# A change to a kernel

A Trainium2 kernel in Tile. Each change is traced through the code before it is run; then its result is given, and at the end why.

## The inputs

From the reference program:

~~~python
D_MODEL = 2048
BATCH = 1
SEQ = 256
DEPTH = 2
CTX_LEN = 256
GRID_W = 64
CHUNK = 128
EPS = 1e-6
A_HEADS = 4
A_DIM = 128
A_WIDTH = A_HEADS * A_DIM
B_HEADS = 8
B_KV_HEADS = 2
HEAD_DIM = 128
B_GROUP = B_HEADS // B_KV_HEADS
B_WIDTH = B_HEADS * HEAD_DIM
B_KV_WIDTH = B_KV_HEADS * HEAD_DIM
WINDOW = 128
ROPE_THETA = 10000.0
ROPE_FREQS = HEAD_DIM // 4
C_GROUPS = 4
C_DIM = 128
C_WIDTH = C_GROUPS * C_DIM
MIX_WIDTH = A_WIDTH + B_WIDTH + C_WIDTH
SPLIT_SIZES = (A_WIDTH, A_WIDTH, A_WIDTH, B_WIDTH, B_KV_WIDTH, B_KV_WIDTH, B_WIDTH, C_WIDTH, C_WIDTH)
IN_COLS = 3 * A_WIDTH + 2 * B_WIDTH + 2 * B_KV_WIDTH + 2 * C_WIDTH
NEG_INF = -1e30
kernel_name = "hybrid_gmlp_swa_fnet_diffusion_trunk"
_drawn_inputs = setup_inputs
def setup_inputs(seed: int = 0) -> dict:
    key = jax.random.key(seed)
    ks = jax.random.split(key, 20)
    nrm = jax.random.normal
    f32 = jnp.float32
    return {
        "x": nrm(ks[0], (BATCH, SEQ, D_MODEL), f32),
        "c": nrm(ks[1], (BATCH, D_MODEL), f32),
        "ctx": nrm(ks[2], (BATCH, CTX_LEN, D_MODEL), f32),
        "c_ctx": nrm(ks[3], (D_MODEL,), f32),
        "w_mod": nrm(ks[4], (DEPTH, D_MODEL, 3 * D_MODEL), f32) * D_MODEL ** -0.5,
        "b_mod": nrm(ks[5], (DEPTH, 3 * D_MODEL), f32) * 0.01,
        "g_pre": 1.0 + 0.01 * nrm(ks[6], (DEPTH, D_MODEL), f32),
        "g_post": 1.0 + 0.01 * nrm(ks[7], (DEPTH, D_MODEL), f32),
        "w_in": nrm(ks[8], (DEPTH, D_MODEL, IN_COLS), f32) * D_MODEL ** -0.5,
        "w_out": nrm(ks[9], (DEPTH, MIX_WIDTH, D_MODEL), f32) * MIX_WIDTH ** -0.5,
        "g_sgu": 1.0 + 0.01 * nrm(ks[10], (DEPTH, A_WIDTH), f32),
        "w_sgu": nrm(ks[11], (DEPTH, A_HEADS, CHUNK, CHUNK), f32) * CHUNK ** -0.5,
        "b_sgu": nrm(ks[12], (DEPTH, A_HEADS, CHUNK), f32) * 0.01,
        "sink": nrm(ks[13], (DEPTH, B_HEADS), f32) * 0.5,
        "w_fourier": nrm(ks[14], (DEPTH, C_GROUPS, C_DIM, C_DIM), f32) * C_DIM ** -0.5,
        "b_fourier": nrm(ks[15], (DEPTH, C_GROUPS, C_DIM), f32) * 0.01,
    }
def setup_inputs(seed=0):
    import zlib
    import numpy as np
    out = dict(_drawn_inputs(seed))
    spreads = {}
    factors = {'b_mod': 3.051,
     'g_pre': 5.301,
     'g_post': 7.411,
     'g_sgu': 8.0,
     'b_sgu': 8.0,
     'sink': 8.0,
     'b_fourier': 8.0}
    for name, (base, spread) in spreads.items():
        noise = np.random.default_rng([zlib.crc32(name.encode()), seed]).standard_normal(out[name].shape)
        drawn = base * np.exp(spread * noise) if base else spread * noise
        out[name] = __import__('jax').numpy.asarray(drawn.astype(out[name].dtype))
    for name, factor in factors.items():
        out[name] = (out[name] * factor).astype(out[name].dtype)
    return out
~~~

## The kernel

This version passes the check below. Parts that the changes do not touch are left out, as marked.

~~~python
from contextlib import ExitStack
import concourse.bass as bass
import concourse.tile as tile
from concourse import mybir
from concourse._compat import with_exitstack
F32 = mybir.dt.float32
F32R = mybir.dt.float32r
BF16 = mybir.dt.bfloat16
AF = mybir.ActivationFunctionType
ALU = mybir.AluOpType
P = 128
D = 2048
KT = D // P
S = 256
T = 2 * S
EPS = 1e-6
SCALE = 128 ** -0.5
NEG = -1e30
ORDER = [0, 1, 2, 3, 12, 13, 14, 15, 4, 5, 6, 7, 8, 9, 10, 11]
PAIRS, ALONE = [0, 2, 4, 6], list(range(8, KT))
COL = dict(au=0, av=512, ag=1024, q=1536, k=2560, v=2816, bg=3072, cx=4096, cg=4608)
def units():
    u = []
    u += [("av", COL["av"], 512, 4 * i, 4) for i in range(4)]
    u += [("au01", COL["au"], 256, 8 * i, 8) for i in range(2)]
    u += [(f"au{h}", COL["au"] + 128 * h, 128, 0, 16) for h in (2, 3)]
    u += [(f"cx{h}", COL["cx"] + 128 * h, 128, 0, 16) for h in range(4)]
    u += [(f"ag{h}", COL["ag"] + 128 * h, 128, 0, 16) for h in range(4)]
    u += [(f"cg{h}", COL["cg"] + 128 * h, 128, 0, 16) for h in range(4)]
    u += [(f"k{h}", COL["k"] + 128 * h, 128, 0, 16) for h in range(2)]
    u += [("v", COL["v"], 256, 8 * i, 8) for i in range(2)]
    u += [(f"q{h}", COL["q"] + 128 * h, 128, 0, 16) for h in range(8)]
    u += [(f"bg{h}", COL["bg"] + 128 * h, 128, 0, 16) for h in range(8)]
    return u
UNITS = units()
UIDX = {}
for _i, _u in enumerate(UNITS):
    UIDX.setdefault(_u[0], []).append(_i)
CONST = [("ident", 128), ("sel", 2), ("selq", 32), ("cos", 256), ("sin", 256), ("cc", 128), ("sc", 128),
# ... lines 40 to 44 left out
NCONST = _o
NFIRST = 162
NKEEP = COFF["m0"][0]
VEC = [("bmod", 48), ("gpre", 16), ("gpost", 16), ("gsgu", 4), ("bf", 4)]
# ... lines 49 to 52 left out
NVEC = _o
@with_exitstack
def trunk_kernel(ctx: ExitStack, tc: tile.TileContext, xT, xhalf, cT, wss, wsl, wmod, win, wout0, wout1, const, vec, rows,
                 wmat, bs, sink, out):
    nc = tc.nc
    V, A, G, PE, DMA = nc.vector, nc.scalar, nc.gpsimd, nc.tensor, nc.sync
    pool = ctx.enter_context(tc.tile_pool(name="sb", bufs=1))
    psum = ctx.enter_context(tc.tile_pool(name="ps", bufs=1, space=bass.MemoryType.PSUM))
    W2K = 7
    cnt = [0]
    def sb(shape, dt, tag, bufs=1):
        cnt[0] += 1
        return pool.tile(shape, dt, tag=tag, bufs=bufs, name=f"{tag}_{cnt[0]}")
    def w2k(shape, dt=F32):
        return sb(shape, dt, "w2k", W2K)
    def mm_ps(name="mm"):
        cnt[0] += 1
        return psum.tile([P, 512], F32, tag="mm", bufs=6, name=f"ps_{name}_{cnt[0]}")
    def ms_ps(name="ms"):
        cnt[0] += 1
        return psum.tile([P, 512], F32, tag="ms", bufs=2, name=f"ps_{name}_{cnt[0]}")
    ct = sb([P, KT, 2], F32, "ct")
    DMA.dma_start(ct, cT)
    vecs = sb([P, 2, NVEC], F32, "vecs")
    DMA.dma_start(vecs, vec)
    cst = sb([P, NKEEP - P], F32, "cst")
    ones = sb([P, P], F32, "ones")
    V.memset(ones, 1.0)
    mhalf = sb([P, 4], F32, "mhalf")
    V.memset(mhalf, -0.5)
    zero4 = sb([P, 4], F32, "zero4")
    V.memset(zero4, 0.0)
    cs = sb([P, KT, 2], F32, "cs")
    A.activation(cs, ct, AF.Silu)
    cpad = sb([P, KT, 32], F32, "kt0")
    V.memset(cpad, 0.0)
    V.tensor_copy(cpad[:, :, 0:2], cs)
    class low:
        def __init__(self, n):
            self.n = n
        def __enter__(self):
            self.p = tc.cur_priority
            tc.cur_priority = self.p + self.n
        def __exit__(self, *a):
            tc.cur_priority = self.p
    def cc(name):
        o, w = COFF[name]
        return cst[:, o - P:o - P + w]
    def vc(l, name):
        o, w = VOFF[name]
        return vecs[:, l, o:o + w]
    identr = sb([P, P], F32R, "identr")
    ident = identr.bitcast(F32)
# ... lines 106 to 109 left out
    def mod_cols(l, cb, ps8):
# ... lines 111 to 115 left out
        else:
            dst = (gs[l] if what == 1 else gg0)[:, sl]
            g = vc(l, "gpre" if what == 1 else "gpost")[:, sl].unsqueeze(2).to_broadcast([P, 4, 2])
            V.scalar_tensor_tensor(out=dst, in0=ps8, scalar=1.0 if what == 1 else 0.0, in1=b,
                                   op0=ALU.add, op1=ALU.add)
            V.tensor_tensor(out=dst, in0=dst, in1=g, op=ALU.mult)
    def mod_start(k0, nk):
        ps = ms_ps("mod")
        n = 2 * P * nk
        for kg in range(4):
            src = wss[PAIRS.index(k0), kg] if nk == 2 else wsl[ALONE.index(k0), kg]
            if nk == 1:
                tags = (("mraw", "mraw", "macc", "vv"), ("mg", "mgl", "yo0 yo1", "yo2 yo3"))[k0 % 2][kg]
            else:
                tags = " ".join(f"{t}{8 + 2 * kg + i}" for i in range(2) for t in ("hh", "hl"))
            tags = tags.split()
            ws, step = [], 4 // len(tags)
            for kk, tag in zip(range(0, 4, step), tags):
                w = sb([P, step, n], F32, tag, 2 if tag == "mraw" else 1)
                DMA.dma_start(w, src[:, kk:kk + step])
                ws += [w[:, i] for i in range(step)]
            for kk in range(4):
                PE.matmul(ps[32 * kk:32 * kk + 32, 0:n], cpad[:, kg * 4 + kk], ws[kk], start=kg == 0,
                          stop=kg == 3, tile_position=(0, 32 * kk))
            if kg < 3:
                yield
        r = w2k([P, n])
        V.transpose(r, ps[:, 0:n])
        yield
        ps = ms_ps("modc")
        rv = r.rearrange("p (j q c) -> p j q c", q=4, c=32)
        for q in range(4):
            PE.matmul(ps[32 * q:32 * q + 32, 0:4 * nk], cc("selq"), rv[:, :, q, 0:2], start=True, stop=True,
                      tile_position=(0, 32 * q))
        v = ps[:, 0:4 * nk].rearrange("p (j s) -> p j s", s=2)
        sl = slice(k0, k0 + nk)
        bm = vc(0, "bmod")
        def wide(c):
            return c.unsqueeze(2).to_broadcast([P, nk, 2])
        V.scalar_tensor_tensor(out=gs[0][:, sl], in0=v[:, 0:nk], scalar=1.0, in1=wide(bm[:, 16 + k0:16 + k0 + nk]),
                               op0=ALU.add, op1=ALU.add)
        V.tensor_tensor(out=gs[0][:, sl], in0=gs[0][:, sl], in1=wide(vc(0, "gpre")[:, sl]), op=ALU.mult)
        V.tensor_tensor(out=sh[0][:, sl], in0=v[:, nk:2 * nk], in1=wide(bm[:, sl]), op=ALU.add)
    def mod_dve(l, cb, red):
        acc = sb([P, 2, 512], F32, "macc")
        for kg in range(4):
            for kk in range(4):
                if kk % 2 == 0:
                    w = sb([P, 2, 512], F32, "mraw", 2)
# ... lines 165 to 174 left out
        t = sb([P, 2, 512], F32, "mraw", 2)
# ... lines 176 to 186 left out
        ps = ms_ps("modc")
# ... lines 188 to 199 left out
                    w = sb([P, 2, 512], F32, "mraw", 2)
# ... lines 201 to 214 left out
        ps = ms_ps("gate")
        PE.matmul(ps, ones, g1[c], start=True, stop=True)
        V.tensor_tensor(out=g1[c], in0=r[0], in1=ps, op=ALU.add)
        V.tensor_tensor(out=g1[c], in0=g1[c], in1=r[1], op=ALU.mult)
    def mod_rest():
        yield from mod_four(0, range(8, 12))
        yield from mod_four(1, range(4, 8))
        yield from mod_four(1, range(0, 4))
        while "acc" not in state:
            yield
        yield from mod_gate1()
    state = {"ctx": [], "phase": "", "owed": 0.0}
    mods = mod_rest()
    LAG = 400
    YF = [5.0, 2.8], [6.0, 5.2]
    RATE = dict(au0=2, cx0=2.2, ag0=2.2, cg0=2.2, k0=2, v0=2, q0=1.8, bg0=2.2, out0=2.8,
                k1=2.5, v1=2.5, q1=1, bg1=0.3, out1=1.4)
    NEAR = [1] * 6 + [0] * 6 + [1, 2, 3]
    LOWC = 60
    YT = 3.0
    GATES = {4: 0}, {0: 1}, {0: 2, 14: 3}, {}
    YH = 2.0
    NX, LATE = 4, 6
    YX, YR, YC, YE = 1.0, 0.8, 1.5, 5.0
    YQ, YA, YB = [5.5, 6.0], [10.0, 8.0], [3.8, 4.0]
    def pace():
        state["owed"] += RATE.get(state["phase"], 0.0) / 2
        while state["owed"] >= 1:
            state["owed"] -= 1
            with low(LAG), tc.issue_after(W.last.ins):
                next(mods, None)
    class Later:
        def __init__(self):
            self.now, self.tasks = 0.0, []
        def add(self, gen, delay=0.0):
            self.tasks.append([self.now + delay, gen])
        def step(self, t):
            d = next(t[1], None)
            if d is None:
                self.tasks.remove(t)
            else:
                t[0] = max(t[0], self.now) + d
        def tick(self, dt):
            self.now += dt
            for t in list(self.tasks):
                if t[0] <= self.now:
                    self.step(t)
        def flush(self):
            while self.tasks:
                self.step(min(self.tasks, key=lambda t: t[0]))
    later = Later()
    HELD = 3
    NHI, NLO, NRAW = 4, 4, 3
    TAIL = [(("mraw", 2), ("mraw", 2)), (("macc", 1), ("ws bsb", 1)),
            (("yo8 yo9", 1), ("yo10 yo11", 1)), (("yo12 yo13", 1), ("yo14 yo15", 1))]
    BACK = 8
    class Stream:
        AHEAD = 3
        def __init__(self):
            self.src, self.out, self.pos, self.stop = [], [], 0, 0
            self.place, self.behind = {}, {}
            for l in range(2):
                def half(name, i, h):
                    return win[l, UIDX[name][i], h]
                for i in range(2):
                    self.src += [half("av", 2 * i, 0), half("au01", i, 0), half("av", 2 * i, 1),
                                 half("av", 2 * i + 1, 0), half("au01", i, 1), half("av", 2 * i + 1, 1)]
                for i, u in enumerate(UNITS):
                    if u[0] not in ("av", "au01"):
                        self.src += [win[l, i, 0], win[l, i, 1]]
                if l == 0:
                    self.src += [wout0[j, i] for j in range(KT) for i in range(2)]
                else:
                    self.src += [wout1[c, i] for c in range(4) for i in range(8)]
                if l == 0:
                    n = len(self.src) - 2 * HELD
                    self.place[n] = (("mraw", 2), ("mraw", 2))
                    self.place[n + 1] = (("macc", 1), ("mg", 1))
            for i, tags in enumerate(TAIL):
                self.place[len(self.src) - len(TAIL) + i] = tags
        def emit(self):
            tags = self.place.get(len(self.out), (("whi", NHI), ("wlo", NLO)))
            r = sb([P, 1024], F32, "raw", NRAW)
            DMA.dma_start(r, self.src[len(self.out)])
            hi, lo = ([sb([P, 1024 // len(t[0].split())], F32R, tag, t[1]) for tag in t[0].split()] for t in tags)
            with ExitStack() as after:
                for i in self.behind.get(len(self.out), ()):
                    after.enter_context(tc.issue_after(i.ins))
                n = 1024 // max(len(hi), len(lo))
                for i in range(0, 1024, n):
                    c = slice(i, i + n)
                    ph, pl = part((hi, lo), c)
                    A.copy(ph, r[:, c])
                    self.last = V.tensor_tensor(out=pl, in0=r[:, c], in1=ph.bitcast(F32), op=ALU.subtract)
            self.out.append((hi, lo))
        def fetch(self):
            while len(self.out) < min(self.pos + 1 + (NEAR[self.pos] if self.pos < len(NEAR) else self.AHEAD), self.stop or len(self.src)):
                self.emit()
        def next(self):
            self.fetch()
            pace()
            self.pos += 1
            return self.out[self.pos - 1]
    W = Stream()
    def mm3(ps, st, mv, start, stop):
        PE.matmul(ps, st[0], mv[0], start=start, stop=False)
        PE.matmul(ps, st[0], mv[1], start=False, stop=False)
        PE.matmul(ps, st[1], mv[0], start=False, stop=stop)
    def part(w, c):
        def of(t):
            if not isinstance(t, list):
                return t[:, c]
            n = t[0].shape[-1]
            return t[c.start // n][:, c.start % n:c.start % n + c.stop - c.start]
        return of(w[0]), of(w[1])
    split = {}
    def split_into(hi, lo, src):
        A.copy(hi, src)
        V.tensor_tensor(out=lo, in0=src, in1=hi.bitcast(F32), op=ALU.subtract)
        return hi, lo
    def split_of(src, tag):
        n = src.shape[-1]
        return split_into(sb([P, n], F32R, tag + "h"), sb([P, n], F32R, tag + "l"), src)
    def rstd_cols(sums, n, dim):
        t = sb([P, 4], F32, "rs_a", 2)
        V.tensor_scalar(out=t[:, :n], in0=sums, scalar1=1.0 / dim, scalar2=EPS, op0=ALU.mult, op1=ALU.add)
        r = sb([P, 4], F32, "rs_b", 2)
        G.tensor_tensor(out=r[:, :n], in0=t[:, :n], in1=mhalf[:, :n], op=ALU.pow)
        return r
    def rstd_diag(sums, n, dim):
        r = rstd_cols(sums, n, dim)
        dg = w2k([P, n, P])
        for j in range(n):
            V.tensor_scalar(out=dg[:, j], in0=ident, scalar1=r[:, j:j + 1], scalar2=None, op0=ALU.mult)
        return dg
    def col_sums(ps, q, n, start=True, stop=True):
        if start:
            PE.matmul(ps[:, 0:n], ones, zero4[:, 0:n], start=True, stop=False)
        for j in range(n):
            PE.matmul(ps[:, j:j + 1], q[:, j * P:(j + 1) * P], ones[:, 0:1], start=False, stop=stop and j == n - 1)
    def bcast(dg, n):
        ps = ms_ps("rb")
        PE.matmul(ps[:, 0:n * P], ones, dg.rearrange("p a b -> p (a b)"), start=True, stop=True)
        return ps
    yo = [None] * KT
    hh = [None] * KT
    hl = [None] * KT
    def new_h(k):
        hh[k] = sb([P, T], F32R, f"hh{k}")
        hl[k] = sb([P, T], F32R, f"hl{k}")
    def h_of(l, k, sl):
        if l == 0:
            return hh[k][:, sl], hl[k][:, sl]
        s, a = sl.start // S, sl.start % S
        t, b = (hh, hl)[s][k], a + sl.stop - sl.start
        return t[:, a:b], t[:, S + a:S + b]
    def make_h(l, k, rb, streams):
        t = w2k([P, T])
        for s in streams:
            sl = slice(s * S, (s + 1) * S)
            rsl = slice((s - streams[0]) * S, (s - streams[0] + 1) * S)
            V.scalar_tensor_tensor(out=t[:, sl], in0=yo[k][:, sl], scalar=gs[l][:, k, s:s + 1],
                                   in1=rb[:, rsl], op0=ALU.mult, op1=ALU.mult)
        for s in streams:
            sl = slice(s * S, (s + 1) * S)
            first = A.activation(h_of(l, k, sl)[0], t[:, sl], AF.Identity, bias=sh[l][:, k, s:s + 1])
        for s in streams:
            sl = slice(s * S, (s + 1) * S)
            hi, lo = h_of(l, k, sl)
            last = V.scalar_tensor_tensor(out=lo, in0=t[:, sl], scalar=sh[l][:, k, s:s + 1],
                                          in1=hi.bitcast(F32), op0=ALU.add, op1=ALU.subtract)
        return first, last
    def add_sq(acc, src, sl, first):
        if first:
            A.activation(acc[:, sl], src, AF.Square)
        else:
            q = w2k([P, T])
            A.activation(q[:, sl], src, AF.Square)
            V.tensor_tensor(out=acc[:, sl], in0=acc[:, sl], in1=q[:, sl], op=ALU.add)
    FULL, LAT, CTX = slice(0, T), slice(0, S), slice(S, T)
    PASS = 0.648 / T
    def tunit(n, sl=None):
        sl = slice(0, n) if sl is None else sl
        ps = mm_ps("t")
        for k in range(KT):
            if k % 8 == 0:
                w = W.next()
            c = slice((k % 8) * P, (k % 8 + 1) * P)
            mm3(ps[:, sl], part(w, c), (hh[k][:, sl], hl[k][:, sl]), k == 0, k == KT - 1)
            later.tick(PASS * n)
        return ps
    def mm2(ps, w, h, k):
        PE.matmul(ps, w[0], h, start=k == 0, stop=False)
        PE.matmul(ps[:, 0:S], w[1], h[:, 0:S], start=False, stop=k == KT - 1)
    def joined(ps):
        t = sb([P, S], F32, "join", 2)
        A.copy(t, ps[:, S:T])
        V.tensor_tensor(out=t, in0=t, in1=ps[:, 0:S], op=ALU.add)
        return t
    def tunit1(streams):
        pss = [mm_ps("t") for _ in streams]
        for k in range(KT):
            if k % 8 == 0:
                w = W.next()
            for s, ps in zip(streams, pss):
                mm2(ps, part(w, slice((k % 8) * P, (k % 8 + 1) * P)), (hh, hl)[s][k], k)
                later.tick(PASS * S)
        return [joined(ps) for ps in pss]
    def hold_unit(ws, sl):
        ps = mm_ps("t")
        for k in range(KT):
            c = slice((k % 8) * P, (k % 8 + 1) * P)
            mm3(ps[:, sl], part(ws[k // 8], c), (hh[k][:, sl], hl[k][:, sl]), k == 0, k == KT - 1)
            later.tick(PASS * (sl.stop - sl.start))
        return ps
    blocks = [(k, 2) for k in PAIRS] + [(k, 1) for k in ALONE]
    def layer(l):
        last = l == 1
        n = S if last else T
        nt = n // P
        ysl = (lambda k: y1[k] if k < 4 else yo[k][:, S:T]) if last else (lambda k: yo[k])
        y1 = {}
        if last:
            a = sb([P, 4, 256], F32, "macc")
            c = [sb([P, 2, S], F32, f"kt{j}") for j in range(2)]
            for j in range(4):
                y1[j], y1[12 + j] = a[:, j], c[j // 2][:, j % 2]
        ytmp = (lambda k: y1.get(k)) if last else ysl
        av = [mm_ps("av") for _ in range(nt)]
        au = [mm_ps("au") for _ in range(2)]
        def start_av(k, ts):
            c = slice((k % 2) * 512, (k % 2 + 1) * 512)
            for t in ts:
                sl = slice(t * P, (t + 1) * P)
                mm3(av[t], h_of(l, k, sl), part(avw, c), k == 0, k == KT - 1)
        def start_au(k):
            for j in range(2):
                c = slice((k % 4) * 256 + j * P, (k % 4) * 256 + (j + 1) * P)
                if last:
                    mm2(au[j], part(auw, c), hh[k], k)
                else:
                    mm3(au[j], part(auw, c), (hh[k], hl[k]), k == 0, k == KT - 1)
            later.tick(PASS * 512 * nt + PASS * n * 2)
        for i, (k0, nk) in enumerate(blocks):
            mod = mod_start(*blocks[i + 1]) if l == 0 and i + 1 < len(blocks) else iter(())
            def step():
                next(mod, None)
            for k in range(k0, k0 + nk):
                made = prep_h(l, k)
            if l == 1 and i == 0:
                W.behind = {len(W.out): made, len(W.out) + 1: made}
                with tc.issue_after(made[0].ins), tc.issue_after(made[1].ins):
                    state["late"]()
            if k0 % 2 == 0:
                avw = W.next()
            if k0 % 4 == 0:
                auw = W.next()
            for _ in range(2 if nk == 2 else 4):
                step()
            start_av(k0, range(nt))
            if nk == 2:
                start_au(k0)
                step()
                step()
                start_av(k0 + 1, range(nt // 2))
            step()
            if nk == 2:
                start_av(k0 + 1, range(nt // 2, nt))
            start_au(k0 + nk - 1)
        if l == 0:
            for k in range(KT):
                yo[k] = sb([P, T], F32, f"yo{k}")
            DMA.dma_start(cst[:, NFIRST - P:], const[:, NFIRST:NKEEP])
            with low(LOWC):
                for name in ("m0", "ct", "nst"):
                    o, w = COFF[name]
                    raw = w2k([P, w])
                    DMA.dma_start(raw, const[:, o:o + w])
                    if w == P:
# ... lines 494 to 501 left out
        bsb = sb([P, 4, P], F32, "bsb")
        DMA.dma_start(bsb, bs[l][None].to_broadcast([P, 4, P]))
        skb = sb([P, 8], F32, "skb")
        DMA.dma_start(skb, sink[l][None].to_broadcast([P, 8]))
        nskb = sb([P, 8], F32, "nskb")
        V.tensor_scalar(out=nskb, in0=skb, scalar1=-1.0, scalar2=None, op0=ALU.mult)
        def branch_a():
            vt = [w2k([P, 512]) for _ in range(nt)]
            ss = sb([P, 4], F32, "ss")
            for j in range(2):
                A.activation(ytmp(j), joined(au[j]) if last else au[j], AF.Gelu_apprx_tanh)
            for t in range(nt):
                A.activation(vt[t], av[t], AF.Gelu_apprx_tanh)
            for t in range(nt):
                A.activation(av[t], vt[t], AF.Square, accum_out=ss[:, t:t + 1])
            r = rstd_cols(ss[:, 0:nt], nt, 512)
            for t in range(nt):
                V.tensor_scalar(out=vt[t], in0=vt[t], scalar1=r[:, t:t + 1], scalar2=None, op0=ALU.mult)
            yield 12.0 if l == 0 else 7.0
            for h in range(4):
                ps = ms_ps("mix")
                for t in range(nt):
                    PE.matmul(ps[:, t * P:(t + 1) * P], vt[t][:, h * P:(h + 1) * P], ws[:, h], start=True, stop=True)
                m = w2k([P, nt, P])
                V.scalar_tensor_tensor(out=m, in0=ps[:, 0:n].rearrange("p (t q) -> p t q", q=P),
                                       scalar=vc(l, "gsgu")[:, h:h + 1],
                                       in1=bsb[:, h].unsqueeze(1).to_broadcast([P, nt, P]),
                                       op0=ALU.mult, op1=ALU.add)
                V.tensor_tensor(out=ytmp(h), in0=ytmp(h), in1=m.rearrange("p t q -> p (t q)"), op=ALU.mult)
                yield (12.0 if h == 1 else 2.0) if l == 0 else (7.0 if h == 1 else 2.0)
        mg = sb([P, 4, 2, P], F32R, "mg"), sb([P, 4, 2, P], F32R, "mgl")
        def fourier_mats():
            for j, nm in enumerate(("cc", "sc")):
                ps = ms_ps("mg")
                PE.matmul(ps, cc(nm), wf.rearrange("p g d -> p (g d)"), start=True, stop=True)
                split_into(mg[0][:, :, j], mg[1][:, :, j], ps.rearrange("p (g d) -> p g d", d=P))
            yield 0.0
        def fourier(g, ps):
            e = w2k([P, n // S, 2, P])
            p2 = ps[:, 0:n].rearrange("p (s t) -> p s t", t=S)
            A.copy(e[:, :, :, 0:1], ps[:, 0:n].rearrange("p (s j t) -> p s j t", j=2, t=P)[:, :, :, 0:1])
# ... lines 543 to 562 left out
            A.activation(ytmp(12 + g), z[:, 0:n], AF.Identity, bias=vc(l, "bf")[:, g:g + 1])
        def rope(hi, lo, ps, ctx=None):
            if ctx is None and hi.shape[-1] > S:
                ctx = ps[:, S:T]
# ... lines 567 to 578 left out
        kt, vv = [], None
        rots, nrot = [], [0]
        def attention(h, ps):
# ... lines 582 to 623 left out
            o, pts = None, []
            def pv(half):
                for j in range(2):
                    kk = 2 * half + j
# ... lines 628 to 647 left out
        def gate(k, ps):
            assert not last or k < 4 or k in state["ctx"]
            th = w2k([P, n])
            A.activation(th, ps[:, 0:n], AF.Tanh, scale=0.5)
            V.scalar_tensor_tensor(out=th, in0=th, scalar=1.0, in1=ps[:, 0:n], op0=ALU.add, op1=ALU.mult)
            V.scalar_tensor_tensor(out=ysl(k), in0=th, scalar=0.5, in1=ysl(k) if 4 <= k < 12 else ytmp(k), op0=ALU.mult, op1=ALU.mult)
        later.add(branch_a())
        later.add(fourier_mats(), 3.0)
        later.tick(0.0)
        state["phase"] = f"au{l}"
        for h in (2, 3):
            ps = tunit1([0])[0] if last else tunit(n)
            A.activation(ytmp(h), ps[:, 0:n], AF.Gelu_apprx_tanh)
        after_start(l)
        state["phase"] = f"cx{l}"
        for g in range(4):
            ps = tunit1([0])[0] if last else tunit(n)
            later.add(fourier(g, ps))
            later.tick(0.0)
# ... lines 667 to 676 left out
        r = sb([P, 4, S], F32, "mgl")
# ... lines 678 to 684 left out
        vv = sb([P, 1024], F32R, "vv"), sb([P, 1024], F32R, "mg")
# ... lines 686 to 707 left out
        src = [ysl(k) for k in range(KT)]
        for i, k in enumerate(ORDER):
            new_h(i)
            A.copy(hh[i][:, 0:n], src[k])
            V.tensor_tensor(out=hl[i][:, 0:n], in0=src[k], in1=hh[i][:, 0:n].bitcast(F32), op=ALU.subtract)
    def o_evac(j, ps, o, acc, streams, first):
        for s in streams:
            sl = slice(s * S, (s + 1) * S)
# ... lines 716 to 718 left out
    def out_proj():
        acc = sb([P, T], F32, "acc")
        state["phase"] = "out0"
        for j in range(KT - HELD):
            ps = tunit(T)
            yo[j] = sb([P, T], F32, f"yo{j}")
            o_evac(j, ps, yo[j], acc, [0, 1], j == 0)
        held = []
        W.stop = len(W.src) // 2
        state["phase"] = ""
        for j in range(KT - HELD, KT):
            held.append([W.next(), W.next()])
            ps = hold_unit(held[-1], LAT)
            yo[j] = sb([P, T], F32, f"yo{j}")
            o_evac(j, ps, yo[j], acc, [0], False)
        later.add(boundary(acc), 1.0)
        for j in range(KT - HELD, KT):
            ps = hold_unit(held[j - KT + HELD], CTX)
            if j < KT - 1:
                with low(200):
                    o_evac(j, ps, yo[j], acc, [1], False)
        state["late"] = lambda: o_evac(KT - 1, ps, yo[KT - 1], acc, [1], False)
        W.stop = 0
        later.flush()
        return acc
    def finish():
# ... lines 745 to 758 left out
        sums = sb([P, 2, 4], F32, "sums")
# ... lines 760 to 765 left out
        def evac(c, t, ps):
# ... lines 767 to 770 left out
            if c == 2:
                V.tensor_reduce(out=tot[:, t:t + 1], in_=sums[:, t, 0:3], axis=mybir.AxisListType.X, op=ALU.add)
                V.tensor_scalar(out=tot[:, t:t + 1], in0=tot[:, t:t + 1], scalar1=1.0 / D, scalar2=EPS,
                                op0=ALU.mult, op1=ALU.add)
        def close(t, ps):
            ms, r = (sb([P, 1], F32, t, 2) for t in ("rs_a", "rs_b"))
            V.tensor_scalar(out=ms, in0=sums[:, t, 3:4], scalar1=1.0 / D, scalar2=tot[:, t:t + 1], op0=ALU.mult,
                            op1=ALU.add)
            G.tensor_tensor(out=r, in0=ms, in1=mhalf[:, 0:1], op=ALU.pow)
            V.tensor_tensor(out=gy[3, t], in0=ps, in1=g1[3], op=ALU.mult)
            for c, i, n in ((0, 0, 256), (0, 256, 256), (1, 0, 512), (3, 0, 512), (2, 0, 512)):
                sl = slice(i, i + n)
                o = gy[c, t][:, sl]
                if c == 3:
                    A.activation(o, o, AF.Copy, scale=r)
                    G.tensor_tensor(out=o, in0=o, in1=x1[c, t], op=ALU.add)
                else:
                    V.scalar_tensor_tensor(out=o, in0=o, scalar=r, in1=x1[c, t][:, sl], op0=ALU.mult, op1=ALU.add)
                DMA.dma_start(out[t * P:(t + 1) * P, c * 512 + i:c * 512 + i + n], o)
        for c in range(4):
# ... lines 791 to 807 left out
            evac(c, 1, pss[1])
        close(1, pss[1])
    rbs = {}
    def rms_of(s, acc, wait):
        ps = ms_ps("rs")
        col_sums(ps, acc, 2)
        dg = rstd_diag(ps[:, 0:2], 2, D)
        yield wait
        return bcast(dg, 2)[:, 0:S]
    def boundary(acc):
        x0s = []
        def load():
            x0s.append(sb([P, 4, S], F32, "raw", NRAW))
            DMA.dma_start(x0s[-1], xhalf[0, len(x0s) - 1])
        for _ in range(2):
            load()
        r0 = yield from rms_of(0, acc[:, LAT], 2.2)
        cs_ps = mm_ps("rs2")
        pend = []
        for k in range(KT):
            if k in (4, 8):
                load()
            V.tensor_tensor(out=yo[k][:, LAT], in0=yo[k][:, LAT], in1=r0, op=ALU.mult)
            (G if k % 2 else V).tensor_tensor(out=yo[k][:, LAT], in0=yo[k][:, LAT], in1=x0s[k // 4][:, k % 4],
                                              op=ALU.add)
            q = w2k([P, S])
            A.activation(q, yo[k][:, LAT], AF.Square)
            pend.append(q)
            if k % NX == NX - 1:
                yield YX
                for i, q in enumerate(pend):
                    kk = k + 1 - len(pend) + i
                    c = slice(32 * (kk % 4), 32 * (kk % 4) + 32)
                    PE.matmul(cs_ps[c, 0:S], ones[:, 0:32], q, start=kk < 4, stop=kk >= KT - 4,
                              tile_position=(0, 32 * (kk % 4)))
                pend = []
        row = w2k([P, S])
        V.tensor_copy(row, cs_ps[:, 0:S])
        yield YR
        ps = ms_ps("rs")
        for j in range(2):
            PE.matmul(ps[:, j:j + 1], row[:, j * P:(j + 1) * P], cc("sel")[:, 0:1], start=True, stop=True)
        dg = rstd_diag(ps[:, 0:2], 2, D)
        yield 2.4
        rb = bcast(dg, 2)
        r = sb([P, S], F32, "rbs", 2)
        V.tensor_copy(r, rb[:, 0:S])
        rbs[0] = r
    def boundary_ctx(acc):
        r = sb([P, S], F32, "rbs", 2)
        r0 = yield from rms_of(1, acc[:, CTX], 3.2)
        A.copy(r, r0)
        acc1 = acc[:, CTX]
        for k in range(KT + LATE):
            if k < KT:
                V.tensor_tensor(out=yo[k][:, CTX], in0=yo[k][:, CTX], in1=r, op=ALU.mult)
                G.dma_start(yo[k][:, CTX], xhalf[1, k // 4][:, k % 4], accum_op=ALU.add)
            i = k - LATE
            if i >= 0:
                q = w2k([P, S]) if i else acc1
                A.activation(q, yo[i][:, CTX], AF.Square)
                if i:
                    V.tensor_tensor(out=acc1, in0=acc1, in1=q, op=ALU.add)
            if k % 2:
                yield YC
        yield YE
        r0 = yield from rms_of(1, acc1, 4.0)
        r = sb([P, S], F32, "rbs", 2)
        V.tensor_copy(r, r0)
        for i, k in enumerate([12, 13, 14, 15] + list(range(12))):
            make_h(1, k, r, [1])
            state["ctx"].append(k)
            if i % 2:
                yield YH
    LOWB = 100
    def lowered(gen):
        while True:
            with low(LOWB):
                d = next(gen, None)
            if d is None:
                return
            yield d
    def after_start(l):
        if l == 1:
            later.add(lowered(boundary_ctx(state["acc"])))
    def prep_h(l, k):
        new_h(k)
        if l == 0:
            return make_h(0, k, rb0, [0, 1])
        return make_h(1, k, rbs[0], [0])
    with tc.manual_schedule(engines={mybir.EngineType.PE}):
        raw = w2k([P, NFIRST])
        DMA.dma_start(raw, const[:, 0:NFIRST])
        A.copy(identr, raw[:, 0:P])
        A.copy(cst[:, 0:NFIRST - P], raw[:, P:])
        for k in range(KT):
            yo[k] = sb([P, T], F32, f"yo{k}")
            DMA.dma_start(yo[k], xT[k])
        acc0 = sb([P, T], F32, "acc")
        for k in range(KT):
            add_sq(acc0, yo[k], FULL, k == 0)
        m = mod_start(*blocks[0])
        next(m)
        ps = ms_ps("rs")
        col_sums(ps, acc0, 4)
        dg = rstd_diag(ps[:, 0:4], 4, D)
        next(m)
        rb = bcast(dg, 4)
        rb0 = w2k([P, T])
        V.tensor_copy(rb0, rb)
        next(m)
        W.emit()
        W.emit()
        list(m)
        layer(0)
        state["acc"] = out_proj()
        layer(1)
        finish()
def _consts():
    import numpy as np
    f = np.float32
    t, d = np.arange(S), np.arange(P)
# ... lines 930 to 932 left out
    axis, half, fr = d // 64, (d // 32) % 2, d % 32
# ... lines 934 to 942 left out
    sel = np.stack([d % 32 == 0, d % 32 == 1], 1)
# ... lines 944 to 947 left out
def kernel(x, c, ctx, c_ctx, w_mod, b_mod, g_pre, g_post, w_in, w_out, g_sgu, w_sgu, b_sgu, sink,
# ... lines 949 to 954 left out
    A = np.ascontiguousarray
# ... lines 956 to 984 left out
    ins, args = {}, []
    for name, a in arrays.items():
        ins[f"in_{name}_dram"] = a
        args.append(nc.dram_tensor(f"in_{name}_dram", a.shape, _mybir.dt.from_np(a.dtype), kind="ExternalInput").ap())
    args.append(nc.dram_tensor("out_0_dram", (S, D), _mybir.dt.from_np(np.dtype("float32")),
# ... lines 990 to 996 left out
~~~

## The check

Each version is built for the chip and then run in the instruction-level simulator with its race detector on. The run must end, and the outputs must be finite and agree with the reference within bounds. A version can fail by a data race, a semaphore race, a deadlock, NaN or inf, wrong values, a read of memory that it has not written, or a refusal by the build. The simulator fills memory that was never written with NaN and refuses most reads of bytes that still belong to an earlier tile. Tile gives a tile its slot at its first write; tiles of one tag take their slots in the order in which the code first writes them, while other ready work may be reordered; a deadlock over slots is found when the kernel is built. The race detector takes semaphore waits and drains, with what follows from them, as order. Queue order serves between TensorE's matmuls and transposes, except in the row-tile case below; on another engine it does not order a compute instruction's write after an earlier compute instruction's read, whatever the distance. It also counts as data races, when nothing orders them, two engines on one PSUM bank and 32-partition quadrant, reads included; two matmuls from different row tiles of one tiling mode into one bank and quadrant; and two Pool instructions in which different Q7 cores both read or both write the same 16 partitions, the cores being counted from each operand's start partition. A wait on an engine's compute instruction covers its earlier compute instructions. Most reads of SBUF or PSUM bytes last written under another tensor's name are refused, padding included.

## Change 1, to the kernel above

~~~diff
--- before.py
+++ after.py
@@ -17,7 +17,7 @@
 SCALE = 128 ** -0.5
 NEG = -1e30
 ORDER = [0, 1, 2, 3, 12, 13, 14, 15, 4, 5, 6, 7, 8, 9, 10, 11]
-PAIRS, ALONE = [0, 2, 4, 6], list(range(8, KT))
+PAIRS, ALONE = [0], list(range(KT))
 COL = dict(au=0, av=512, ag=1024, q=1536, k=2560, v=2816, bg=3072, cx=4096, cg=4608)
 def units():
     u = []
@@ -71,10 +71,9 @@
     def ms_ps(name="ms"):
         cnt[0] += 1
         return psum.tile([P, 512], F32, tag="ms", bufs=2, name=f"ps_{name}_{cnt[0]}")
+    yo = [sb([P, T], F32, f"yo{k}") for k in range(KT)]
     ct = sb([P, KT, 2], F32, "ct")
-    DMA.dma_start(ct, cT)
     vecs = sb([P, 2, NVEC], F32, "vecs")
-    DMA.dma_start(vecs, vec)
     cst = sb([P, NKEEP - P], F32, "cst")
     ones = sb([P, P], F32, "ones")
     V.memset(ones, 1.0)
@@ -83,10 +82,8 @@
     zero4 = sb([P, 4], F32, "zero4")
     V.memset(zero4, 0.0)
     cs = sb([P, KT, 2], F32, "cs")
-    A.activation(cs, ct, AF.Silu)
     cpad = sb([P, KT, 32], F32, "kt0")
     V.memset(cpad, 0.0)
-    V.tensor_copy(cpad[:, :, 0:2], cs)
     class low:
         def __init__(self, n):
             self.n = n
@@ -125,7 +122,8 @@
         for kg in range(4):
             src = wss[PAIRS.index(k0), kg] if nk == 2 else wsl[ALONE.index(k0), kg]
             if nk == 1:
-                tags = (("mraw", "mraw", "macc", "vv"), ("mg", "mgl", "yo0 yo1", "yo2 yo3"))[k0 % 2][kg]
+                odd = ("hh14 hl14", "hh15 hl15") if k0 < 8 else ("yo0 yo1", "yo2 yo3")
+                tags = (("mraw", "mraw", "macc", "vv"), ("mg", "mgl") + odd)[k0 % 2][kg]
             else:
                 tags = " ".join(f"{t}{8 + 2 * kg + i}" for i in range(2) for t in ("hh", "hl"))
             tags = tags.split()
@@ -229,7 +227,10 @@
     YF = [5.0, 2.8], [6.0, 5.2]
     RATE = dict(au0=2, cx0=2.2, ag0=2.2, cg0=2.2, k0=2, v0=2, q0=1.8, bg0=2.2, out0=2.8,
                 k1=2.5, v1=2.5, q1=1, bg1=0.3, out1=1.4)
-    NEAR = [1] * 6 + [0] * 6 + [1, 2, 3]
+    NEAR = [0] * 14 + [1, 2, 3]
+    LOADS = [1, 1, 1, 2, 1, 1, 1, 1, 1, 0, 2, 0, 1, 0, 0, 0]
+    SPLITS = [1, 1, 1, 2, 0, 1, 0, 2, 1, 1, 0, 2, 0, 1, 0, 0]
+    NEXT = 9
     LOWC = 60
     YT = 3.0
     GATES = {4: 0}, {0: 1}, {0: 2, 14: 3}, {}
@@ -267,20 +268,26 @@
     NHI, NLO, NRAW = 4, 4, 3
     TAIL = [(("mraw", 2), ("mraw", 2)), (("macc", 1), ("ws bsb", 1)),
             (("yo8 yo9", 1), ("yo10 yo11", 1)), (("yo12 yo13", 1), ("yo14 yo15", 1))]
+    AU2 = [(("hh12 hl12", 1), ("hh13 hl13", 1)), (("yo4 yo5", 1), ("yo6 yo7", 1))]
     BACK = 8
     class Stream:
         AHEAD = 3
         def __init__(self):
             self.src, self.out, self.pos, self.stop = [], [], 0, 0
+            self.raws = []
             self.place, self.behind = {}, {}
             for l in range(2):
                 def half(name, i, h):
                     return win[l, UIDX[name][i], h]
                 for i in range(2):
-                    self.src += [half("av", 2 * i, 0), half("au01", i, 0), half("av", 2 * i, 1),
-                                 half("av", 2 * i + 1, 0), half("au01", i, 1), half("av", 2 * i + 1, 1)]
+                    a = [half("av", 2 * i, 0), half("au01", i, 0), half("av", 2 * i, 1),
+                         half("av", 2 * i + 1, 0), half("au01", i, 1), half("av", 2 * i + 1, 1)]
+                    if l == 0:
+                        a.insert(3 - i, half("au2", 0, i))
+                        self.place[len(self.src) + 3 - i] = AU2[i]
+                    self.src += a
                 for i, u in enumerate(UNITS):
-                    if u[0] not in ("av", "au01"):
+                    if u[0] not in ("av", "au01") + ("au2",) * (l == 0):
                         self.src += [win[l, i, 0], win[l, i, 1]]
                 if l == 0:
                     self.src += [wout0[j, i] for j in range(KT) for i in range(2)]
@@ -292,21 +299,32 @@
                     self.place[n + 1] = (("macc", 1), ("mg", 1))
             for i, tags in enumerate(TAIL):
                 self.place[len(self.src) - len(TAIL) + i] = tags
+        def load(self):
+            r = sb([P, 1024], F32, "raw", NRAW)
+            DMA.dma_start(r, self.src[len(self.raws)])
+            self.raws.append(r)
+        def emitting(self, cut=1024):
+            if len(self.raws) == len(self.out):
+                self.load()
+            n = len(self.out)
+            r = self.raws[n]
+            tags = self.place.get(n, (("whi", NHI), ("wlo", NLO)))
+            hi, lo = ([sb([P, 1024 // len(t[0].split())], F32R, tag, t[1]) for tag in t[0].split()] for t in tags)
+            self.out.append((hi, lo))
+            cut = min(cut, 1024 // max(len(hi), len(lo)))
+            for i in range(0, 1024, cut):
+                c = slice(i, i + cut)
+                ph, pl = part((hi, lo), c)
+                with ExitStack() as after:
+                    for i in self.behind.get(n, ()):
+                        after.enter_context(tc.issue_after(i.ins))
+                    A.copy(ph, r[:, c])
+                yield
+                self.last = V.tensor_tensor(out=pl, in0=r[:, c], in1=ph.bitcast(F32), op=ALU.subtract)
+                yield
         def emit(self):
-            tags = self.place.get(len(self.out), (("whi", NHI), ("wlo", NLO)))
-            r = sb([P, 1024], F32, "raw", NRAW)
-            DMA.dma_start(r, self.src[len(self.out)])
-            hi, lo = ([sb([P, 1024 // len(t[0].split())], F32R, tag, t[1]) for tag in t[0].split()] for t in tags)
-            with ExitStack() as after:
-                for i in self.behind.get(len(self.out), ()):
-                    after.enter_context(tc.issue_after(i.ins))
-                n = 1024 // max(len(hi), len(lo))
-                for i in range(0, 1024, n):
-                    c = slice(i, i + n)
-                    ph, pl = part((hi, lo), c)
-                    A.copy(ph, r[:, c])
-                    self.last = V.tensor_tensor(out=pl, in0=r[:, c], in1=ph.bitcast(F32), op=ALU.subtract)
-            self.out.append((hi, lo))
+            for _ in self.emitting():
+                pass
         def fetch(self):
             while len(self.out) < min(self.pos + 1 + (NEAR[self.pos] if self.pos < len(NEAR) else self.AHEAD), self.stop or len(self.src)):
                 self.emit()
@@ -341,22 +359,20 @@
         r = sb([P, 4], F32, "rs_b", 2)
         G.tensor_tensor(out=r[:, :n], in0=t[:, :n], in1=mhalf[:, :n], op=ALU.pow)
         return r
-    def rstd_diag(sums, n, dim):
-        r = rstd_cols(sums, n, dim)
-        dg = w2k([P, n, P])
-        for j in range(n):
-            V.tensor_scalar(out=dg[:, j], in0=ident, scalar1=r[:, j:j + 1], scalar2=None, op0=ALU.mult)
-        return dg
     def col_sums(ps, q, n, start=True, stop=True):
         if start:
             PE.matmul(ps[:, 0:n], ones, zero4[:, 0:n], start=True, stop=False)
         for j in range(n):
             PE.matmul(ps[:, j:j + 1], q[:, j * P:(j + 1) * P], ones[:, 0:1], start=False, stop=stop and j == n - 1)
-    def bcast(dg, n):
+    wz = sb([P, T], BF16, "join", 2)
+    def warm(ps, n):
+        for _ in range(n):
+            PE.matmul(ps, wz[:, 0:P], wz, start=True, stop=True)
+    def bcast(r, n):
         ps = ms_ps("rb")
-        PE.matmul(ps[:, 0:n * P], ones, dg.rearrange("p a b -> p (a b)"), start=True, stop=True)
+        for j in range(n):
+            PE.matmul(ps[:, j * P:(j + 1) * P], r[:, j:j + 1].to_broadcast([P, P]), ident, start=True, stop=True)
         return ps
-    yo = [None] * KT
     hh = [None] * KT
     hl = [None] * KT
     def new_h(k):
@@ -368,7 +384,9 @@
         s, a = sl.start // S, sl.start % S
         t, b = (hh, hl)[s][k], a + sl.stop - sl.start
         return t[:, a:b], t[:, S + a:S + b]
-    def make_h(l, k, rb, streams):
+    def make_h(l, k, rb, streams, between=()):
+        if streams[0] == 0:
+            new_h(k)
         t = w2k([P, T])
         for s in streams:
             sl = slice(s * S, (s + 1) * S)
@@ -378,6 +396,7 @@
         for s in streams:
             sl = slice(s * S, (s + 1) * S)
             first = A.activation(h_of(l, k, sl)[0], t[:, sl], AF.Identity, bias=sh[l][:, k, s:s + 1])
+        next(iter(between), None)
         for s in streams:
             sl = slice(s * S, (s + 1) * S)
             hi, lo = h_of(l, k, sl)
@@ -427,7 +446,7 @@
             mm3(ps[:, sl], part(ws[k // 8], c), (hh[k][:, sl], hl[k][:, sl]), k == 0, k == KT - 1)
             later.tick(PASS * (sl.stop - sl.start))
         return ps
-    blocks = [(k, 2) for k in PAIRS] + [(k, 1) for k in ALONE]
+    blocks = [(k, 2) for k in range(0, 8, 2)] + [(k, 1) for k in range(8, KT)]
     def layer(l):
         last = l == 1
         n = S if last else T
@@ -441,45 +460,93 @@
                 y1[j], y1[12 + j] = a[:, j], c[j // 2][:, j % 2]
         ytmp = (lambda k: y1.get(k)) if last else ysl
         av = [mm_ps("av") for _ in range(nt)]
-        au = [mm_ps("au") for _ in range(2)]
+        au = [mm_ps("au") for _ in range(2)] + [ms_ps("au") for _ in range(1 - l)]
+        ws_ = {}
+        def take(k, which=(0,)):
+            for i in which:
+                if k % (2, 4, 8)[i] == 0:
+                    ws_[i] = W.next()
         def start_av(k, ts):
+            avw = ws_[0]
             c = slice((k % 2) * 512, (k % 2 + 1) * 512)
             for t in ts:
                 sl = slice(t * P, (t + 1) * P)
                 mm3(av[t], h_of(l, k, sl), part(avw, c), k == 0, k == KT - 1)
-        def start_au(k):
-            for j in range(2):
-                c = slice((k % 4) * 256 + j * P, (k % 4) * 256 + (j + 1) * P)
+        def start_au(k, heads=(0, 1, 2)):
+            for j in heads[:3 - l]:
+                if j == 2:
+                    c, auw = slice((k % 8) * P, (k % 8 + 1) * P), ws_[2]
+                else:
+                    c, auw = slice((k % 4) * 256 + j * P, (k % 4) * 256 + (j + 1) * P), ws_[1]
                 if last:
                     mm2(au[j], part(auw, c), hh[k], k)
                 else:
                     mm3(au[j], part(auw, c), (hh[k], hl[k]), k == 0, k == KT - 1)
             later.tick(PASS * 512 * nt + PASS * n * 2)
-        for i, (k0, nk) in enumerate(blocks):
-            mod = mod_start(*blocks[i + 1]) if l == 0 and i + 1 < len(blocks) else iter(())
-            def step():
-                next(mod, None)
+        if l == 0:
+            for k in range(KT):
+                m = mod_start(k + 1, 1) if k + 1 < KT else iter([None] * 4)
+                def mods_next():
+                    for _ in range(4):
+                        next(m)
+                    for _ in range(LOADS[k]):
+                        W.load()
+                def h_next():
+                    todo = SPLITS[k]
+                    if k + 1 < KT:
+                        list(m)
+                        e = W.emitting(512) if todo else iter(())
+                        next(e, None)
+                        make_h(0, k + 1, rb0, [0, 1], e)
+                        list(e)
+                        todo -= todo > 0
+                    for _ in range(todo):
+                        W.emit()
+                if k % 2 == 0:
+                    take(k)
+                if k >= NEXT:
+                    mods_next()
+                    start_av(k, range(nt))
+                    if k == KT - 2:
+                        first_stage.close()
+                    h_next()
+                    if k >= KT - 2:
+                        for _ in range(2):
+                            with low(LAG), tc.issue_after(W.last.ins):
+                                next(mods)
+                    take(k, (1, 2))
+                    start_au(k)
+                elif k == 0:
+                    start_av(0, range(nt))
+                    mods_next()
+                    warm(au[2], 3)
+                    h_next()
+                    warm(au[2], 6)
+                    take(0, (1,))
+                    start_au(0, (0, 1))
+                else:
+                    start_av(k, range(nt))
+                    take(k, (1,))
+                    start_au(k, (0,))
+                    mods_next()
+                    start_au(k, (1,))
+                    h_next()
+                    if k == 2:
+                        ws_[2] = W.next()
+                    for i in range(0 if k == 2 else k, k + 1 if k > 1 else 0):
+                        start_au(i, (2,))
+        for i, (k0, nk) in enumerate(blocks if l else ()):
             for k in range(k0, k0 + nk):
-                made = prep_h(l, k)
-            if l == 1 and i == 0:
+                made = make_h(1, k, rbs[0], [0])
+            if i == 0:
                 W.behind = {len(W.out): made, len(W.out) + 1: made}
                 with tc.issue_after(made[0].ins), tc.issue_after(made[1].ins):
                     state["late"]()
-            if k0 % 2 == 0:
-                avw = W.next()
-            if k0 % 4 == 0:
-                auw = W.next()
-            for _ in range(2 if nk == 2 else 4):
-                step()
+            take(k0, (0, 1))
             start_av(k0, range(nt))
             if nk == 2:
                 start_au(k0)
-                step()
-                step()
-                start_av(k0 + 1, range(nt // 2))
-            step()
-            if nk == 2:
-                start_av(k0 + 1, range(nt // 2, nt))
+                start_av(k0 + 1, range(nt))
             start_au(k0 + nk - 1)
         if l == 0:
             for k in range(KT):
@@ -508,7 +575,7 @@
         def branch_a():
             vt = [w2k([P, 512]) for _ in range(nt)]
             ss = sb([P, 4], F32, "ss")
-            for j in range(2):
+            for j in range(len(au)):
                 A.activation(ytmp(j), joined(au[j]) if last else au[j], AF.Gelu_apprx_tanh)
             for t in range(nt):
                 A.activation(vt[t], av[t], AF.Gelu_apprx_tanh)
@@ -517,7 +584,7 @@
             r = rstd_cols(ss[:, 0:nt], nt, 512)
             for t in range(nt):
                 V.tensor_scalar(out=vt[t], in0=vt[t], scalar1=r[:, t:t + 1], scalar2=None, op0=ALU.mult)
-            yield 12.0 if l == 0 else 7.0
+            yield 9.0 if l == 0 else 7.0
             for h in range(4):
                 ps = ms_ps("mix")
                 for t in range(nt):
@@ -528,7 +595,7 @@
                                        in1=bsb[:, h].unsqueeze(1).to_broadcast([P, nt, P]),
                                        op0=ALU.mult, op1=ALU.add)
                 V.tensor_tensor(out=ytmp(h), in0=ytmp(h), in1=m.rearrange("p t q -> p (t q)"), op=ALU.mult)
-                yield (12.0 if h == 1 else 2.0) if l == 0 else (7.0 if h == 1 else 2.0)
+                yield (4.0 if h == 1 else 2.0) if l == 0 else (7.0 if h == 1 else 2.0)
         mg = sb([P, 4, 2, P], F32R, "mg"), sb([P, 4, 2, P], F32R, "mgl")
         def fourier_mats():
             for j, nm in enumerate(("cc", "sc")):
@@ -655,7 +722,7 @@
         later.add(fourier_mats(), 3.0)
         later.tick(0.0)
         state["phase"] = f"au{l}"
-        for h in (2, 3):
+        for h in range(len(au), 4):
             ps = tunit1([0])[0] if last else tunit(n)
             A.activation(ytmp(h), ps[:, 0:n], AF.Gelu_apprx_tanh)
         after_start(l)
@@ -811,9 +878,9 @@
     def rms_of(s, acc, wait):
         ps = ms_ps("rs")
         col_sums(ps, acc, 2)
-        dg = rstd_diag(ps[:, 0:2], 2, D)
+        r = rstd_cols(ps[:, 0:2], 2, D)
         yield wait
-        return bcast(dg, 2)[:, 0:S]
+        return bcast(r, 2)[:, 0:S]
     def boundary(acc):
         x0s = []
         def load():
@@ -847,9 +914,9 @@
         ps = ms_ps("rs")
         for j in range(2):
             PE.matmul(ps[:, j:j + 1], row[:, j * P:(j + 1) * P], cc("sel")[:, 0:1], start=True, stop=True)
-        dg = rstd_diag(ps[:, 0:2], 2, D)
+        r = rstd_cols(ps[:, 0:2], 2, D)
         yield 2.4
-        rb = bcast(dg, 2)
+        rb = bcast(r, 2)
         r = sb([P, S], F32, "rbs", 2)
         V.tensor_copy(r, rb[:, 0:S])
         rbs[0] = r
@@ -890,35 +957,52 @@
     def after_start(l):
         if l == 1:
             later.add(lowered(boundary_ctx(state["acc"])))
-    def prep_h(l, k):
-        new_h(k)
-        if l == 0:
-            return make_h(0, k, rb0, [0, 1])
-        return make_h(1, k, rbs[0], [0])
-    with tc.manual_schedule(engines={mybir.EngineType.PE}):
+    EN = mybir.EngineType
+    first_stage = ExitStack()
+    with tc.manual_schedule(engines={EN.PE}):
+        first_stage.enter_context(tc.manual_schedule(engines={EN.DVE, EN.Activation, EN.SP}))
+        DMA.dma_start(ct, cT)
+        for k in range(KT):
+            DMA.dma_start(yo[k], xT[k])
         raw = w2k([P, NFIRST])
         DMA.dma_start(raw, const[:, 0:NFIRST])
+        DMA.dma_start(vecs, vec)
+        V.memset(wz, 0.0)
+        A.activation(cs, ct, AF.Silu)
+        V.tensor_copy(cpad[:, :, 0:2], cs)
+        sq, idle = mm_ps("rs2"), mm_ps("idle")
+        for k in range(KT):
+            q = w2k([P, T])
+            A.activation(q, yo[k], AF.Square)
+            warm(idle, 1)
+            c = slice(32 * (k % 4), 32 * (k % 4) + 32)
+            PE.matmul(sq[c], ones[:, 0:32], q, start=k < 4, stop=k >= KT - 4, tile_position=(0, 32 * (k % 4)))
         A.copy(identr, raw[:, 0:P])
         A.copy(cst[:, 0:NFIRST - P], raw[:, P:])
-        for k in range(KT):
-            yo[k] = sb([P, T], F32, f"yo{k}")
-            DMA.dma_start(yo[k], xT[k])
-        acc0 = sb([P, T], F32, "acc")
-        for k in range(KT):
-            add_sq(acc0, yo[k], FULL, k == 0)
-        m = mod_start(*blocks[0])
+        row = w2k([P, T])
+        A.copy(row, sq)
+        m = mod_start(0, 1)
         next(m)
+        warm(idle, 2)
         ps = ms_ps("rs")
-        col_sums(ps, acc0, 4)
-        dg = rstd_diag(ps[:, 0:4], 4, D)
+        for j in range(4):
+            PE.matmul(ps[:, j:j + 1], row[:, j * P:(j + 1) * P], cc("sel")[:, 0:1], start=True, stop=True)
+        r0 = rstd_cols(ps[:, 0:4], 4, D)
         next(m)
-        rb = bcast(dg, 4)
-        rb0 = w2k([P, T])
-        V.tensor_copy(rb0, rb)
+        warm(idle, 2)
+        rb = bcast(r0, 4)
+        rb0 = sb([P, T], F32, "acc")
+        A.copy(rb0, rb)
         next(m)
-        W.emit()
-        W.emit()
+        next(m)
+        W.load()
+        warm(idle, 3)
         list(m)
+        warm(idle, 4)
+        e = W.emitting(512)
+        next(e)
+        make_h(0, 0, rb0, [0, 1], e)
+        list(e)
         layer(0)
         state["acc"] = out_proj()
         layer(1)
~~~

### Trace

1. The diff, in order.
 - `PAIRS, ALONE = [0], list(range(KT))`: modulation blocks become single, indexing `wsl` by k0.
 - `yo` is created early; the ct, vecs, Silu and cpad lines move to the end.
 - `mod_start` gives odd k0 below 8 the tags hh14, hl14, hh15, hl15, and other odd k0 yo0 to yo3.
 - `NEAR`, `LOADS`, `SPLITS`, `NEXT = 9` set the pacing.
 - `AU2` places two new stream units in hh12/hl12/hh13/hl13 and yo4 to yo7; `__init__` inserts them.
 - `emit` becomes `load` plus the generator `emitting`.
 - `rstd_diag` goes; `bcast` multiplies a broadcast column by `ident`; `wz` (tag join) and `warm` are added.
 - `make_h` absorbs `new_h` and takes `between`.
 - `layer` gains `au[2]` in an ms bank, `take`, `start_au(k, heads)` and a per-k loop for layer 0.
 - `branch_a` delays and loop bounds change.
 - The head of the kernel is rewritten with `first_stage` and `sq`/`idle` banks.

2. Startup: who writes the moved data? `DMA.dma_start(ct, cT)` precedes `A.activation(cs, ct, AF.Silu)`, and `V.tensor_copy(cpad[:, :, 0:2], cs)` precedes `mod_start(0, 1)`. `wz` gets `V.memset(wz, 0.0)` before the first `warm`. `cst` and `identr` are copied from `raw` before `cc("sel")` and `bcast` read them. Each read has its writer under the same name.

3. PSUM at startup. `sq` and `idle` take two of the six mm banks; `sq` ends with `A.copy(row, sq)` and `idle` with the last `warm(idle, 4)`. Layer 0 then takes four `av` and two `au`, six in all. `sq[c]` uses `tile_position=(0, 32 * (k % 4))`: one row tile, four quadrants of output, each opened by `start=k < 4`. The Trainium skill on PSUM says that groups in different quadrants of one bank are independent. `au[2]` holds one of the two ms banks, so "mod" and "modc" alternate in the other: `V.transpose(r, ps[:, 0:n])` reads "mod" before "modc" is written. This closes.

4. `bcast` operands: r[:, j] stretched to 128 columns is the stationary operand and `ident` the moving one, so out[m, n] is the sum over p of r[p, j]·I[p, n], which is r[n, j] in every row. That is the earlier diagonal product, with F32 on both sides.

5. Stream order for layer 0. At i=0, `a.insert(3, ...)` and `place[3] = AU2[0]`; then len(src) is 7, and i=1 gives `a.insert(2, ...)` and `place[9] = AU2[1]`. Positions: 0 av, 1 au01, 2 av, 3 au2 first half, 4 av, 5 au01, 6 av, 7 av, 8 au01, 9 au2 second half, 10 av, 11 av, 12 au01, 13 av. The initial load plus sum(LOADS)=13 makes 14, and the initial split plus sum(SPLITS)=13 also makes 14.

6. Does consumption follow that order? First trips: k=0 takes 0 by `take(k)` and 1 by `take(0, (1,))`. k=2 takes 2, then `ws_[2] = W.next()` takes 3, and heads 2 of k=0..2 run. k=4 takes 4 and 5; k=6 takes 6. At k=8, `take(k)` takes 7. Since 8 >= 9 is false, the last branch runs: `take(k, (1,))` takes 8, and `if k == 2` does not hold. Position 9 is not taken into `ws_[2]`.

7. Is position 9 picked up later? At k=9, `take(k, (1, 2))` tests 9 % 4 and 9 % 8, both non-zero. At k=10, `take(k)` draws the next item into `ws_[0]`, and that is position 9, the second half of au2, used as av weights. `k % 8 == 0` for `which=2` is met only at k=0 and k=8, and neither trip passes 2. So `ws_[2]` stays at position 3 through k=15. On its own this would make av and head 2 wrong, and shift the whole stream by one.

8. Does the stale `ws_[2]` meet a slot before values matter? Position 3 lives in `AU2[0]`: hi is the tiles [hh12, hl12], lo is [hh13, hl13], each of 512 columns and one slot. In `start_au`, j=2 uses `slice((k % 8) * P, ...)`: k=8..11 read columns 0..511 (hh12, hh13), and k=12..15 read columns 512..1023 (hl12, hl13), as `part` selects `t[c.start // n]`. So the last reader of the old hl12 tile is the head-2 matmul of k=15.

9. Who needs the hl12 slot? At k=11, `h_next` runs `make_h(0, 12, rb0, [0, 1], e)`, whose `new_h(12)` makes a new hl12 tile with bufs=1, and `V.scalar_tensor_tensor(out=lo, ...)` is its first write. That write must wait for release of the old tile, which depends on all its accessors, `start_au(15)` included.

10. Can `start_au(15)` run first? PE is under `tc.manual_schedule(engines={EN.PE})`, so its instructions keep code order. At k=12, `start_av(12, ...)` reads `hl[12]`, the new tile, and stands before `start_au(12)` and `start_au(15)`. The loop is: the new hl12 write waits for `start_au(15)`; that stands behind `start_av(12)` on PE; `start_av(12)` waits for the new hl12 write. No other slot for tag hl12 exists. The cycle closes on every schedule. The tag hl13 repeats it through `make_h(0, 13)`.

11. Would the cycle exist if the second half had been taken at k=8? Then the old hl12 would last be read at k=7, and its release would precede k=11. So the cycle comes from k=8 going down the branch without `which=2`, not from the tags themselves.

12. Remaining places, briefly. raw slots: loads lead splits by at most three (10 against 7 at k=7, before `h_next` splits), within NRAW=3. yo4 to yo7 for position 9 are written at k=8, after `make_h(0, 7)` read yo7. The hh14/hl14/hh15/hl15 modulation tiles serve k0=1, 3, 5, 7 and end before `make_h(0, 14)`. None of these fails earlier. Parts of `mod_four` and `finish` are left out and carry no weight here.

13. Weighing. Two effects share one cause: shifted weights, which would give wrong values at run time, and a slot cycle on hl12 that stops scheduling while the kernel is built. The cycle is met first and does not depend on timing. The forecast is a deadlock over slots found at the build.

Verdict before the run: it deadlocks (chance of passing: 3 in 100).

### Result

The version deadlocked.

~~~text
DeadlockException: Deadlock detected!
Tile hl12_245_1162 (needed by I-1169, InstTensorScalarPtr from kernel.py::403) is waiting for a slot of tag 'hl12' of pool 'sb' (bufs=1); all of that tag's slots are held by hl12_116_492.
Tile raw_334_1553 (needed by I-1554, InstDMACopy from kernel.py::304) is waiting for a slot of tag 'raw' of pool 'sb' (bufs=3); all of that tag's slots are held by raw_229_1069, raw_230_1071, raw_257_1217.
Tile mraw_288_1391 (needed by I-1392, InstDMACopy from kernel.py::163) is waiting for a slot of tag 'mraw' of pool 'sb' (bufs=2); all of that tag's slots are held by mraw_263_1258, mraw_264_1264.
Tile skb_1259_7187 (needed by I-7188, InstDMACopy from kernel.py::572) is waiting for a slot of tag 'skb' of pool 'sb' (bufs=1); all of that tag's slots are held by skb_319_1484.
If the tiles on a line above must be live at the same time, raise bufs= for their tag or give some of them another tag.
  line 1075, in kernel: with _tile.TileContext(nc) as tc:
~~~

## Trying a fix

Steps 6 to 10 found it. hl12_245_1162, needed by I-1169, is the new hl12 of step 9; hl12_116_492 is the old stream tile behind the stale `ws_[2]`. `NEXT = 9` keeps k=8 out of `take(k, (1, 2))`; it must be 8.

~~~diff
--- before.py
+++ after.py
@@ -231,5 +231,5 @@
     LOADS = [1, 1, 1, 2, 1, 1, 1, 1, 1, 0, 2, 0, 1, 0, 0, 0]
     SPLITS = [1, 1, 1, 2, 0, 1, 0, 2, 1, 1, 0, 2, 0, 1, 0, 0]
-    NEXT = 9
+    NEXT = 8
     LOWC = 60
     YT = 3.0
~~~

At k=8 `h_next` splits position 9, and `take(k, (1, 2))` then draws 8 and 9. The old hl12 and hl13 are last read at k=7, before `make_h(0, 12)`. Fourteen items are drawn, matching loads, splits and `NEAR`; the four whi and three raw slots recount cleanly. The modulation matmuls for k=9 now precede `start_av(8)`, but wait on nothing behind it. A hidden fault in left-out lines or the rewritten startup remains possible, though less likely. Chance of passing: 88 in 100.

The patched version passed the check.

The run passed, which confirms step 11: with position 9 taken at k=8, neither the hl12 wait nor any other deadlock in the message remains. The patched version was not run on a chip. The patch cures the fault. It gives up the last trip of the interleaved order: at k=8 the modulation matmuls now precede `start_av`, and all `start_au` work follows `h_next`. That no left-out line hid a fault is confirmed for this check only.

## Why change 1 failed

The deciding rule comes from Tile's slot release: a tile gives up its slot only after all its accessors, and TensorE keeps code order under `manual_schedule`. Before the change no stream weights lay in the slots of later hh and hl tiles. The pair modulation borrowed hh8 to hl15 only for matmuls that stood ahead of those tiles' readers, and au heads 2 and 3 ran afterwards from the whi and wlo slots.

On a chip. The build stops while the instructions are being ordered, so no program exists and nothing reaches a chip.

The trace in hindsight. The forecast was right. Steps 6 to 10 decided it, and they hold; the patched version's pass bears out step 11.

Step 1 calls the two `au2` halves "two new stream units". They are not new: before the change they stood later in the layer 0 stream and used the whi and wlo slots. The change moves them forward and gives them other slots.

The second fault of step 7, position 9 drawn as av weights, is absent from the patched version, which takes it into `ws_[2]` at k=8; its wrong values were never run.

To carry over. When a change interleaves a further weight unit into a stream and lends its halves the slots of later tiles, check trip by trip that every position is taken in turn, and that the last read of each half precedes, in the kept TensorE order, the first reader of the tile that reuses its slot.
